# A change to a kernel

A Trainium2 kernel in raw Bass. Each change is traced through the code before it is run; then its result is given, and at the end why.

## The inputs

From the reference program:

~~~python
D_MODEL = 2048
BATCH = 1
SEQ = 512
DEPTH = 1
PLE_DIM = 256
D_FF = 4 * D_MODEL
MIX_WIDTH = D_MODEL
HG_WIDTH = MIX_WIDTH // 2
HG_HEAD_DIM = 128
HG_HEADS = HG_WIDTH // HG_HEAD_DIM
GLA_WIDTH = MIX_WIDTH - HG_WIDTH
GLA_HEADS = 4
GLA_DV = GLA_WIDTH // GLA_HEADS
GLA_DK = GLA_DV // 2
GLA_KEY_WIDTH = GLA_HEADS * GLA_DK
GLA_GATE_RANK = 16
GLA_GATE_NORM = 16.0
CONV_WIDTH = 4
CHUNK = 64
EPS = 1e-6
SPLIT_POINTS = (
    HG_WIDTH,
    2 * HG_WIDTH,
    3 * HG_WIDTH,
    4 * HG_WIDTH,
    4 * HG_WIDTH + GLA_KEY_WIDTH,
    4 * HG_WIDTH + 2 * GLA_KEY_WIDTH,
    4 * HG_WIDTH + 2 * GLA_KEY_WIDTH + GLA_WIDTH,
    4 * HG_WIDTH + 2 * GLA_KEY_WIDTH + 2 * GLA_WIDTH,
)
IN_WIDTH = 4 * HG_WIDTH + 2 * GLA_KEY_WIDTH + 2 * GLA_WIDTH + GLA_GATE_RANK
CONV_CH = 2 * GLA_KEY_WIDTH + GLA_WIDTH
kernel_name = "hgrn2_gla_parallel_hybrid"
_drawn_inputs = setup_inputs
def setup_inputs(seed: int = 0) -> dict:
    key = jax.random.key(seed)
    ks = jax.random.split(key, 24)
    f32 = jnp.float32
    def nrm(k, shape, scale):
        return jax.random.normal(k, shape, f32) * scale
    def gain(k, shape):
        return 1.0 + 0.02 * jax.random.normal(k, shape, f32)
    return {
        "x": nrm(ks[0], (BATCH, SEQ, D_MODEL), 1.0),
        "p": nrm(ks[1], (DEPTH, BATCH, SEQ, PLE_DIM), 1.0),
        "g_mix": gain(ks[2], (DEPTH, D_MODEL)),
        "w_in": nrm(ks[3], (DEPTH, D_MODEL, IN_WIDTH), D_MODEL ** -0.5),
        "lb_logits": nrm(ks[4], (DEPTH, HG_WIDTH), 1.0),
        "g_hg_norm": gain(ks[5], (DEPTH, HG_WIDTH)),
        "conv_w": nrm(ks[6], (DEPTH, CONV_WIDTH, CONV_CH), CONV_WIDTH ** -0.5),
        "w_gla_gate": nrm(ks[7], (DEPTH, GLA_GATE_RANK, GLA_KEY_WIDTH), GLA_GATE_RANK ** -0.5),
        "b_gla_gate": nrm(ks[8], (DEPTH, GLA_KEY_WIDTH), 0.1),
        "g_gla_norm": gain(ks[9], (DEPTH, GLA_WIDTH)),
        "w_out": nrm(ks[10], (DEPTH, MIX_WIDTH, D_MODEL), MIX_WIDTH ** -0.5),
        "g_mlp": gain(ks[11], (DEPTH, D_MODEL)),
        "w_up": nrm(ks[12], (DEPTH, D_MODEL, D_FF), D_MODEL ** -0.5),
        "w_down": nrm(ks[13], (DEPTH, D_FF, D_MODEL), D_FF ** -0.5),
        "g_ple": gain(ks[14], (DEPTH, D_MODEL)),
        "w_pg": nrm(ks[15], (DEPTH, D_MODEL, D_MODEL), D_MODEL ** -0.5),
        "w_pp": nrm(ks[16], (DEPTH, PLE_DIM, D_MODEL), PLE_DIM ** -0.5),
        "g_final": gain(ks[17], (D_MODEL,)),
    }
def setup_inputs(seed=0):
    import zlib
    import numpy as np
    out = dict(_drawn_inputs(seed))
    spreads = {}
    factors = {'g_mix': 2.698,
     'g_hg_norm': 88.39,
     'w_gla_gate': 4.88,
     'b_gla_gate': 41.476,
     'g_gla_norm': 93.001,
     'g_mlp': 11.916,
     'g_ple': 200.0,
     'g_final': 22.337,
     'p': 8.0,
     'w_pg': 8.0,
     'w_pp': 8.0}
    for name, (base, spread) in spreads.items():
        noise = np.random.default_rng([zlib.crc32(name.encode()), seed]).standard_normal(out[name].shape)
        drawn = base * np.exp(spread * noise) if base else spread * noise
        out[name] = __import__('jax').numpy.asarray(drawn.astype(out[name].dtype))
    for name, factor in factors.items():
        out[name] = (out[name] * factor).astype(out[name].dtype)
    return out
~~~

## The kernel

This version passes the check below. Parts that the changes do not touch are left out, as marked.

~~~python
import math
from contextlib import ExitStack
import concourse.bass as bass
from concourse import mybir
F32 = mybir.dt.float32
F32R = mybir.dt.float32r
BF16 = mybir.dt.bfloat16
U8 = mybir.dt.uint8
ALU = mybir.AluOpType
ACT = mybir.ActivationFunctionType
ds = bass.ds
P = 128
S = 512
NT = S // P
D = 2048
KT = D // P
HG_HEADS, GLA_HEADS = 8, 4
HEADS = HG_HEADS + GLA_HEADS
HG_W = HG_HEADS * P
GLA_KW = GLA_HEADS * P
GLA_W = GLA_HEADS * 2 * P
RANK = 16
IN_W = 4 * HG_W + 2 * GLA_KW + 2 * GLA_W + RANK
FF = 4 * D
PLE = 256
EPS = 1e-6
GATE_NORM = 16.0
CONV = 4
# ... lines 29 to 34 stand in the diff
SPLIT = 8
PARTS = 4
PART_AT = {1: (0, 0), 4: (0, 1), 6: (0, 2), 8: (1, 0), 9: (0, 3), 10: (1, 1), 12: (1, 2), 14: (1, 3)}
BEHIND = 6
FIRST_BANK = 6
AFTER = 3
ALPHA_AT = 10
COL_Q, COL_F, COL_I, COL_G = 0, HG_W, 2 * HG_W, 3 * HG_W
COL_GQ = 4 * HG_W
COL_GK = COL_GQ + GLA_KW
COL_GV = COL_GK + GLA_KW
COL_GR = COL_GV + GLA_W
COL_CODE = IN_W - P
HG_UNITS, GLA_UNITS = 4, 6
U_HG = 0
U_CODE = U_HG + HG_UNITS * HG_HEADS
U_GLA = U_CODE + 1
U_OUT = U_GLA + GLA_UNITS * GLA_HEADS
U_MLP = U_OUT + KT
CH = 8
PAIRS = CH // 2
CHUNKS = FF // P // CH
UPS = CHUNKS * CH
U_DOWN = U_MLP + UPS
OUT_BANKS = ((1, 0, 6, 7), (2, 3, 4, 5))
OUT_QUADS = KT // 4
HALF = S // 2
GROUPS = 2 * CHUNKS
PRODUCTS = 7
HUS = 2 * PRODUCTS
GATES = GROUPS * HUS
GATE_HUS = 9
ROUNDS = ((0, (0, 1, 2, 3)), (1, (0, 1, 2, 3)), (2, (0, 1, 2, 3)), (3, (0, 1)), (3, (2, 3)))
LAST = len(ROUNDS) - 1
QUADS = (0, 8, 4, 12)
FORM_AT = (0, 1, 3, 4, 5, 2, 6)
FORM_A11, FORM_A12, FORM_SUMS = 0, 1, 3
UP_PAIRS = UPS // 2
UP_SLOTS = PRODUCTS * UP_PAIRS
TSUM_AT = (0, 1, 2, 3, 0, 1, 2, 0)
V_CONV, V_MIX, V_MLP, V_PLE, V_FINAL = 0, 64, 80, 96, 112
W_HG, W_GLA, W_LB, W_BG = 0, 8, 16, 24
N_VEC2 = 28
Y_EARLY = 2
SIG_V, SIG_A = 4, 3
POOL_STEPS = 9 + 6 * LEVELS + 4 + 1
LEVEL_AT = [(3, 0), (3, 256), (4, 0), (4, 256), (5, 0), (5, 256), (6, 0)]
class Head:
    def __init__(self, kind, h):
        self.gla = kind == "gla"
        self.h = h
        self.H = HG_HEADS + h if self.gla else h
        self.vt = 2 if self.gla else 1
        self.units = GLA_UNITS if self.gla else HG_UNITS
        self.late = 5 if self.gla else 4
    def before(self, per_hg, per_gla):
        return per_hg * HG_HEADS + per_gla * self.h if self.gla else per_hg * self.h
    def sigmoid(self, what, j=0):
        if self.gla:
            return 2 * HG_HEADS + GLA_UNITS * self.h + (4 if what == "gate" else 0) + j
        return 2 * self.h + (1 if what == "gate" else 0)
    def operands(self):
        return self.sigmoid("conv", 1) if self.gla else self.sigmoid("key")
    def unit(self, j):
        return Unit(U_GLA + j, GLA_UNITS, self.h) if self.gla else Unit(U_HG + j, HG_UNITS, self.h)
class Unit:
    def __init__(self, first, per=0, i=0):
        self.first, self.per, self.i = first, per, i
        self.u = first + per * i
        self.slot = first % 2
        self.turn = first // 2 + per // 2 * i
    def next(self):
        return Unit(self.first + 1, self.per, self.i)
def build(nc, x, p, g_mix, w_in, lb_logits, g_hg_norm, conv_w, w_gla_gate, b_gla_gate, g_gla_norm,
          w_out, g_mlp, w_up, w_down, g_ple, w_pg, w_pp, g_final, out):
    x_tok = x[0].rearrange("(t q) d -> q t d", q=P)
    p_tok = p[0, 0].rearrange("(t q) d -> q t d", q=P)
    out_tok = out[0].rearrange("(t q) d -> q t d", q=P)
    w_in_k = w_in[0].rearrange("(k q) n -> q k n", q=P)
    w_out_k = w_out[0].rearrange("(k q) n -> q k n", q=P)
    w_up_k = w_up[0].rearrange("(k q) n -> q k n", q=P)
    w_down_k = w_down[0].rearrange("(k q) n -> q k n", q=P)
    w_pg_k = w_pg[0].rearrange("(k q) n -> q k n", q=P)
    w_pp_k = w_pp[0].rearrange("(k q) n -> q k n", q=P)
    h_dram = nc.dram_tensor("h_scratch", (4, P, 4, S), F32, kind="Internal").ap()
    forms_dram = nc.dram_tensor("forms_scratch", (CHUNKS, 2 * PRODUCTS, P, PAIRS, HALF), F32, kind="Internal").ap()
    ctx = ExitStack()
    with ctx:
        def sb(name, shape, dt=F32, stack=None):
            return (stack or ctx).enter_context(nc.sbuf_tensor(name, shape, dt))
        def sem(name):
            return ctx.enter_context(nc.semaphore(name))
# ... lines 127 to 137 stand in the diff
        vec2 = sb("vec2", [P, N_VEC2])
        lb_e = sb("lb_e", [P, HG_HEADS])
        lb_r = sb("lb_r", [P, HG_HEADS])
        lb = sb("lb", [P, HG_HEADS])
        minus_one_plus_lb = sb("minus_one_plus_lb", [P, HG_HEADS])
        one_col = sb("one_col", [P, 1])
        ln_scale_col = sb("ln_scale_col", [P, 1])
        ln_shift_col = sb("ln_shift_col", [P, 1])
        x_sum = sb("x_sum", [P, NT * NT])
# ... lines 147 to 153 stand in the diff
        w_gate = y[:, KT - 3, :]
        x_in = y[:, :, :].rearrange("q (t c) s -> q t (c s)", t=NT)
        def mx(name, shape, dt=F32):
            return sb(name, shape, dt, reg2)
        zf = mx("zf", [P, S])
        zq = mx("zq", [P, S])
        zv = mx("zv", [P, 2, S])
        kk = mx("kk", [P, S])
        b = mx("b", [P, S])
        tmp = mx("tmp", [P, 3, S])
        kl = mx("kl", [P, 4, 256])
        kk_back = mx("kk_back", [P, NT // 2, P])
        kd_back = mx("kd_back", [P, P])
        zv_back = mx("zv_back", [P, 2, NT // 2, P])
        ql = mx("ql", [P, 4, 256])
        conv_in = mx("conv_in", [P, CONV - 1 + S])
        masks = mx("masks", [P, LEVELS, 256], U8)
        mask_diag = mx("mask_diag", [P, S], U8)
        scan_mask = mx("scan_mask", [P, S], BF16)
        zg = mx("zg", [P, 2, S])
        ez = mx("ez", [P, S])
        norm = mx("norm", [P, 3, S])
        A = mx("A", [P, NT * S])
        V = mx("V", [P, NT, 2 * P])
        decay01 = mx("decay01", [P, 1])
        w_gate_h = mx("w_gate_h", [P, P])
        x_square = zg[:, 0, :]
        x_rs_diag = norm[:, 2, :]
        rows1 = norm[:, 0, 0:P]
        rows2 = norm[:, 1, 0:P]
        mask_f = V[:, 0:2, :].rearrange("q a c -> q (a c)")
        reg2.close()
        reg1.close()
        def at(name, offset, shape, dt=F32):
            return nc.alloc_sbuf_tensor_at(name, shape, dt, offset=offset)
        h = at("h", region1 + KT * D, [P, KT, S])
        region2 = region1 + 2 * KT * D
        araw = at("araw", region2, [P, 4, S])
        ring = at("ring", region1 + 4 * D, [P, 3, D])
        sums = at("sums", region2 + 11 * D, [P, 4, HALF])
        stage = at("stage", region2 + 4 * D, [P, PRODUCTS, 2, HALF], F32R)
# ... lines 195 to 202 stand in the diff
        tsum = at("tsum", region2 + 4 * D, [P, 4, 4, HALF])
        up_s3 = at("up_s3", region2 + 11 * D, [P, KT // 2, P])
        minus_a = rs_u[:, 0:HALF]
        x1 = at("x1", region1, [P, 4, S], F32R)
        x2 = at("x2", region2, [P, 12, S], F32R)
        x3 = at("x3", region0, [P, 16, S], F32R)
        out_row0 = at("out_row0", region1, [P, D])
        out_rows = at("out_rows", region2, [P, 3, D])
        gate_e = at("gate_e", region0 + 16 * D, [P, NT, S])
        gate_inv = at("gate_inv", region0 + 20 * D, [P, 2, S])
        pp = at("pp", region0 + 22 * D, [P, NT, S])
        g_out = at("g_out", region0 + 26 * D, [P, D])
        squares = at("squares", region0 + 30 * D, [P, S])
        p_in = at("p_in", region0 + 32 * D, [P, NT, PLE])
        pp_raw = at("pp_raw", region0 + 34 * D, [P, 2, S])
        p_hi = at("p_hi", region0 + 36 * D, [P, 2, S], F32R)
        p_lo = at("p_lo", region0 + 38 * D, [P, 2, S], F32R)
        bank = [ctx.enter_context(nc.psum_tensor(f"bank{i}", [P, S], F32)) for i in range(8)]
        rows_landed, gate_landed, p_landed = sem("rows_landed"), sem("gate_landed"), sem("p_landed")
        w11_landed, w12_landed, w21_landed, w22_landed = (
            sem("w11_landed"), sem("w12_landed"), sem("w21_landed"), sem("w22_landed"))
        form_landed = [sem(f"form_landed{j}") for j in range(PRODUCTS)]
        pg_landed = [sem(f"pg_landed{i}") for i in range(3)]
        pp_landed, g_landed, form_stored = sem("pp_landed"), sem("g_landed"), sem("form_stored")
        x_landed = [sem(f"x_landed{c}") for c in range(NT)]
        h_landed = sem("h_landed")
        out_stored = sem("out_stored")
        raw_landed = [sem("raw_landed0"), sem("raw_landed1")]
        mix_landed = sem("mix_landed")
        first_landed = [sem(f"first_landed{j}") for j in range(PARTS - 1)]
        first_hi, first_lo = sem("first_hi"), sem("first_lo")
        pool_step, vec_ps, vec_ready, lb_step, lb_exp = (
            sem("pool_step"), sem("vec_ps"), sem("vec_ready"), sem("lb_step"), sem("lb_exp"))
        w_hi_ready, w_lo_ready = sem("w_hi_ready"), sem("w_lo_ready")
        z_done, z_evac = sem("z_done"), sem("z_evac")
        u_hi_ready, u_lo_ready = sem("u_hi_ready"), sem("u_lo_ready")
        y_lo_ready = sem("y_lo_ready")
        u_read = sem("u_read")
        xT_ps = sem("xT_ps")
        x_squared, x_stat_step, x_stat_act = sem("x_squared"), sem("x_stat_step"), sem("x_stat_act")
        diag_ready, last_squared = sem("diag_ready"), sem("last_squared")
        stat_ps = sem("stat_ps")
        decay_act, decay_step = sem("decay_act"), sem("decay_step")
        b_ready = sem("b_ready")
        sig_step, sig_act = sem("sig_step"), sem("sig_act")
        gate_zeroed, alpha_w, alpha_ps, conv_step = (
            sem("gate_zeroed"), sem("alpha_w"), sem("alpha_ps"), sem("conv_step"))
        kk_turned = sem("kk_turned")
        diff_ready, exp_ready, level_ready = sem("diff_ready"), sem("exp_ready"), sem("level_ready")
        diag_done, scores_done, cross_done, vT_done = (
            sem("diag_done"), sem("scores_done"), sem("cross_done"), sem("vT_done"))
        diag_placed, level_placed, cross_placed, v_placed = (
            sem("diag_placed"), sem("level_placed"), sem("cross_placed"), sem("v_placed"))
        decay01_ready, cross_exp, cross_ready = sem("decay01_ready"), sem("cross_exp"), sem("cross_ready")
        o_done, osq_act, osq_ready, osq_ready_hg, norm_ps = (
            sem("o_done"), sem("osq_act"), sem("osq_ready"), sem("osq_ready_hg"), sem("norm_ps"))
        norm_step, norm_act = sem("norm_step"), sem("norm_act")
        y_step, y_ready = sem("y_step"), sem("y_ready")
        a_ready, sum_step, form_hi, form_lo = sem("a_ready"), sem("sum_step"), sem("form_hi"), sem("form_lo")
        h_turned, x_raw, x_step, xs_sum = sem("h_turned"), sem("x_raw"), sem("x_step"), sem("xs_sum")
        x22_hi, x22_ready = sem("x22_hi"), sem("x22_ready")
        xd_hi, xd_ready, xs_hi, xs_ready = sem("xd_hi"), sem("xd_ready"), sem("xs_hi"), sem("xs_ready")
        h_saved = [sem(f"h_saved{i}") for i in range(3)]
        h_back = [sem(f"h_back{b}") for b in range(4)]
        up_landed = [[sem(f"up_landed{i}{u}") for u in range(2)] for i in range(2)]
        up_hi_ready, up_lo_ready, up_sum, up_done = (
            sem("up_hi_ready"), sem("up_lo_ready"), sem("up_sum"), sem("up_done"))
        up_copied, up_added, up_relu = sem("up_copied"), sem("up_added"), sem("up_relu")
        out_done, out_added, mix_squared = sem("out_done"), sem("out_added"), sem("mix_squared")
        mlp_step, mlp_act = sem("mlp_step"), sem("mlp_act")
        half_hi, half_lo, half_done, first_done, added = (
            sem("half_hi"), sem("half_lo"), sem("half_done"), sem("first_done"), sem("added"))
        w_sum, t3_ready = sem("w_sum"), sem("t3_ready")
        xg_turned, xg_hi, xg_lo = sem("xg_turned"), sem("xg_hi"), sem("xg_lo")
        h_squared, rs_step, rs_act = sem("h_squared"), sem("rs_step"), sem("rs_act")
        gate_done, exp_done, inv_act, gate_step, pp_placed = (
            sem("gate_done"), sem("exp_done"), sem("inv_act"), sem("gate_step"), sem("pp_placed"))
        out_squared, gained = sem("out_squared"), sem("gained")
        last_gained = sem("last_gained")
        tok_step, tok_act, tok_scaled, tok_scaled_act = (
            sem("tok_step"), sem("tok_act"), sem("tok_scaled"), sem("tok_scaled_act"))
        def right(t, lv):
            return t.rearrange("q (n c) -> q n c", c=2 << lv)[:, :, 1 << lv:2 << lv]
        def left(t, lv):
            return t.rearrange("q (n c) -> q n c", c=2 << lv)[:, :, 0:1 << lv]
        def halves(t, lv):
            return t.rearrange("q (n c) -> q n c", c=1 << lv)
        def diag_blocks(lv=None):
            v = A[:, :].rearrange("q (i c) -> q i c", c=512)[:, :, 0:P]
            if lv is None:
                return v
            return v.rearrange("q i (n c) -> q i n c", c=2 << lv)[:, :, :, 1 << lv:2 << lv]
        def row(v, i):
            return v[:, i * P:(i + 1) * P]
        def tiles_of(t, odd):
            return t.rearrange("q (a b c) -> q b a c", b=2, c=P)[:, odd, :, :]
        def back(t):
            return t[:, :, ::-1]
        def left_of_tiles(t, lv, odd):
            v = t.rearrange("q (a b n c) -> q b a n c", b=2, n=P // (2 << lv), c=2 << lv)[:, odd, :, :, 0:1 << lv]
            return v[:, :, ::-1, ::-1] if odd else v
        def packed(t, lv, odd):
            v = t.rearrange("q (a n c) -> q a n c", n=P // (2 << lv), c=2 << lv)
            return v[:, :, :, 1 << lv:2 << lv] if odd else v[:, :, :, 0:1 << lv]
        def load_mix(engine):
            engine.dma_start(rows1[V_MIX:V_MIX + KT, :], g_mix[0].rearrange("(c q) -> c q", q=P)).then_inc(mix_landed, 16)
        def load_rows(engine):
            groups = [(rows2, at, n, g.rearrange("(c q) -> c q", q=P))
                      for at, n, g in ((W_LB, 8, lb_logits[0]), (W_HG, 8, g_hg_norm[0]), (W_GLA, 8, g_gla_norm[0]),
                                       (W_BG, 4, b_gla_gate[0]))]
            groups += [(rows1, V_CONV, 64, conv_w[0].rearrange("j (c q) -> (j c) q", q=P))]
            groups += [(rows1, at, KT, g.rearrange("(c q) -> c q", q=P))
                       for at, g in ((V_MLP, g_mlp[0]), (V_PLE, g_ple[0]), (V_FINAL, g_final))]
            for rows, at, n, src in groups:
                engine.dma_start(rows[at:at + n, :], src).then_inc(rows_landed, 16)
        def part_cols(j):
            return slice(j * D // PARTS, (j + 1) * D // PARTS)
        def group(G):
            return G // 2, G % 2
        def w_half(s):
            at = (s + 2) % 4
            return slice(at % 2 * 4 * HALF, (at % 2 + 1) * 4 * HALF), at // 2
        def hi_half(s):
            cols, at = w_half(s)
            return w_hi[:, at, cols]
        def lo_half(s):
            cols, at = w_half(s)
            return w_lo[:, at, cols]
        def r11(G):
            return ring[:, 0, :] if G else w_raw[:, 0, :]
        def r12(G):
            return ring[:, 1, :]
        def r21(G):
            return w_raw[:, 1, :]
        def r22(G):
            return w_raw[:, 0, :] if G % 2 else ring[:, 2, :]
        def r5(G):
            return ring[:, 2, :] if G % 2 else w_raw[:, 0, :] if G else raw2[:, 1, :]
        def raw_up(p, u):
            return raw2[:, u, :] if p % 2 else w_raw[:, 1 - u, :]
        def block_up(p, f, k):
            return raw_up(p, f).rearrange("q (i b m) -> q i b m", b=2, m=P)[:, :, k, :]
# ... lines 345 to 358 stand in the diff
            first, second = araw[:, 2 * (i % 2), :], araw[:, 2 * (i % 2) + 1, :]
            return first[:, 0:HALF], first[:, HALF:S], second[:, 0:HALF], second[:, HALF:S]
        def blocks_of_a(p):
            return araw[:, 2 * p % 4, :], araw[:, (2 * p + 1) % 4, :]
        def part(t, i):
            return t[:, i * 4 * HALF:(i + 1) * 4 * HALF]
        def block_of_h(b, t):
            return h[:, 4 * b:4 * b + 4, t * P:(t + 1) * P]
        def by_tile(ps):
            return ps.rearrange("q (k c) -> q k c", c=P)
        def turn_tile(n):
            return QUADS[n // 4] + n % 4
        def xg(n, lo):
            if n < 2:
                return x1[:, 2 * n + lo, :]
            if n < 8:
                return x2[:, 2 * n + lo - 4, :]
            return x3[:, 2 * (n - 8) + lo, :]
        def quad(q, i):
            return w_pg_k[:, QUADS[i]:QUADS[i] + 4, q * S:(q + 1) * S]
        def round_of(q, t):
            return q + (q == NT - 1 and t >= 2)
        def gate_clamped(q, t):
            return 5 * NT * q + ((1, 2, 7, 12) if q < NT - 1 else (1, 2, 11, 16))[t]
        def gate_added(q, t):
            return 5 * NT * q + ((6, 11, 16, 20) if q < NT - 1 else (6, 10, 15, 20))[t]
        def out_row(t):
            return out_rows[:, t - 1, :] if t else out_row0[:, :]
        def round_done(q, t):
            return sum(len(tiles) - 1 for _, tiles in ROUNDS[:round_of(q, t)]) + ROUNDS[round_of(q, t)][1].index(t) + 1
        def h_tile(k, t):
            return h[:, k, t * P:(t + 1) * P]
        def turn_bank(n):
            return bank[2 + n % 4 if n < 8 else (1, 0, 6, 7, 6, 7, 1, 3)[n - 8]]
        def place_in(r, pos):
            return pos if pos < 4 else pos - 1
        def half_unit_of(r, pos):
            z = place_in(r, pos)
            return (z + 4) % 8 if r == LAST - 1 else z
        def quad_of(r, pos):
            return NT * r + (place_in(r, pos) // 2 if r < LAST else place_in(r, pos) // 2 - 2)
        def split_of(r, pos):
            return gate_hu(r, pos) - (4 if r == LAST else 0)
        def gate_hu(r, pos):
            return GATES + GATE_HUS * r + pos
        block = ctx.enter_context(nc.Block())
        @block.sync
        def _(sp):
            def load_x(c):
                sp.dma_start(x_in[:, :, c * S:(c + 1) * S], x_tok[:, :, c * S:(c + 1) * S]).then_inc(x_landed[c], 16)
            def load(unit, src, k, at=0):
                if not isinstance(at, int):
                    sp.compute_val(at * 4)
                if not isinstance(unit.u, int) or unit.u >= 2:
                    sp.wait_ge(w_lo_ready, unit.u - 1)
                sp.dma_start(w_raw[:, unit.slot, :].rearrange("q (k m) -> q k m", k=k), src)\
                    .then_inc(raw_landed[unit.slot], 16)
            def load_hg(hd, j):
                col = (COL_F, COL_Q, COL_I, COL_G)[j] + hd.h * P
                load(hd.unit(j), w_in_k[:, :, ds(col, P)], KT, col)
            def load_out(n):
                q, i = n // OUT_QUADS, n % OUT_QUADS
                load(Unit(U_OUT + n), w_out_k[:, 4 * i:4 * i + 4, q * S:(q + 1) * S], 4)
            first = Head("hg", 0)
            def load_part(j):
                k, n = j * KT // PARTS, KT // PARTS
                sp.dma_start(w_raw[:, 0, part_cols(j)].rearrange("q (k m) -> q k m", k=n),
                             w_in_k[:, k:k + n, COL_F:COL_F + P])\
                    .then_inc(first_landed[j] if j < PARTS - 1 else raw_landed[0], 16)
            load_x(0)
            load_part(0)
            load_x(1)
            for j in range(1, PARTS):
                load_part(j)
            load_rows(sp)
            load_x(2)
            load_hg(first, 1)
            load_x(3)
            load_hg(first, 2)
            load_hg(first, 3)
# ... lines 439 to 471 left out
            def load_form(c, j):
                f = FORM_AT[j]
                sp.wait_ge(form_stored, 16 * PAIRS * (c + 1))
                sp.dma_start(forms[:, f, :, :].rearrange("q l (k s) -> q l k s", k=PAIRS).bitcast(F32),
# ... lines 476 to 498 left out
            for p in range(2, UP_PAIRS):
                sp.wait_ge(up_lo_ready, PRODUCTS * (p - 2) + 6)
                load_up(p, 1)
                sp.wait_ge(up_lo_ready, PRODUCTS * (p - 2) + 7)
# ... lines 503 to 505 left out
            last_pair = PRODUCTS * (UP_PAIRS - 1)
# ... lines 507 to 538 left out
            for G in range(GROUPS):
# ... lines 540 to 569 left out
                for j in range(4, PRODUCTS):
# ... lines 571 to 597 left out
        def _(pool):
# ... lines 599 to 610 left out
            step = 9
            for lv in range(LEVELS + 1):
# ... lines 613 to 619 left out
                pool.wait_ge(pool_step, step)
                pool.memset(m, 1.0).then_inc(pool_step, 1)
                pool.wait_ge(pool_step, step + 1)
                if diagonal:
# ... lines 624 to 627 left out
                    pool.wait_ge(pool_step, step + 3)
                    pool.tensor_copy(mask_diag[:], m).then_inc(pool_step, 1)
                    step += 4
# ... lines 631 to 637 left out
                pool.wait_ge(pool_step, step + 3)
# ... lines 639 to 644 left out
                pool.wait_ge(pool_step, step + 5)
                pool.tensor_copy(masks[:, lv, :], m).then_inc(pool_step, 1)
                step += 6
            pool.memset(conv_in[:, 0:CONV - 1], 0.0).then_inc(pool_step, 1)
            assert step + 1 == POOL_STEPS
# ... lines 650 to 668 left out
        def _(act):
            load_mix(act)
            act.preload_act_table_set("natural_log_exp_and_others")
            def split_hi(unit, done):
# ... lines 673 to 675 left out
                act.activation(w_hi[:, unit.slot, :], w_raw[:, unit.slot, :], ACT.Copy).then_inc(w_hi_ready, 1)
            def rms_ln_exp(buf, step, count, done, n):
                act.wait_ge(step, count)
# ... lines 679 to 790 left out
            def part_hi(u, j):
# ... lines 792 to 795 left out
                act.activation(w_hi[:, u, part_cols(j)], w_raw[:, u, part_cols(j)], ACT.Copy)\
# ... lines 797 to 805 left out
            for k in range(KT):
# ... lines 807 to 809 left out
                act.activation(u_hi[:, k, :], bank[2 + k % 6][:, :], ACT.Identity,
# ... lines 811 to 829 left out
            def split_y(tiles):
                for k in tiles:
                    act.activation(u_hi[:, k, :], y[:, k, :], ACT.Copy).then_inc(u_hi_ready, 1)
# ... lines 833 to 884 left out
            def up_hi(s):
                p, j = s // PRODUCTS, s % PRODUCTS
# ... lines 887 to 939 left out
            def forms_hi(p, sums_too=True):
# ... lines 941 to 944 left out
                act.activation(stage[:, FORM_A11, 0, :], a[0][:, 0:HALF], ACT.Copy).then_inc(form_hi, 1)
# ... lines 946 to 949 left out
            def copy_up(p, dst, bk, sign, kind=ACT.Copy):
                act.activation(dst, bank[bk + p % 2][:, 0:HALF], kind, scale=sign).then_inc(up_copied, 1)
            def last_copy(p):
                act.wait_ge(up_done, PRODUCTS * p + 7)
                copy_up(p, blocks_of_a(p)[0][:, HALF:S], 0, -1.0, ACT.Relu)
            def square_up(p):
                a1, a2 = blocks_of_a(p)
                act.wait_ge(up_added, 3 * p + 1)
                act.activation(a1[:, 0:HALF], a1[:, 0:HALF], ACT.Relu).then_inc(up_relu, 1)
# ... lines 959 to 965 left out
            def copies(p, j):
                a1, a2 = blocks_of_a(p)
                if j in (1, 3, 4, 5):
                    act.wait_ge(up_done, PRODUCTS * p + j)
                if j == 1:
# ... lines 971 to 976 left out
                    copy_up(p, a1[:, 0:HALF], 0, 1.0)
                    if p == 0:
                        x_sums_hi(7)
                if j == 3:
                    copy_up(p, a2[:, 0:HALF], 0, 1.0)
                if j == 4:
                    copy_up(p, a2[:, HALF:S], 4, -1.0)
# ... lines 984 to 1013 left out
            for s in range(UP_SLOTS):
                p, j = s // PRODUCTS, s % PRODUCTS
# ... lines 1016 to 1180 left out
        def _(v):
            def split_lo(unit):
                v.wait_ge(w_hi_ready, unit.u + 1)
                if isinstance(unit.u, int) and unit.u == U_CODE:
                    hi = w_hi[:, unit.slot, :].rearrange("q (k c) -> q k c", c=P)
# ... lines 1186 to 1189 left out
                v.tensor_tensor(w_lo[:, unit.slot, :], w_raw[:, unit.slot, :],
                                w_hi[:, unit.slot, :].bitcast(F32), ALU.subtract).then_inc(w_lo_ready, 1)
# ... lines 1192 to 1194 left out
            def mean_square(buf, ps, n, step):
                v.tensor_scalar(buf[0], ps, 1.0 / n, EPS, ALU.mult, ALU.add).then_inc(step, 1)
            def refine(buf, out_, step, n, done, count):
                v.wait_ge(done, count)
                v.tensor_tensor(buf[2], buf[1], buf[1], ALU.mult).then_inc(step, 1)
                v.wait_ge(step, n + 1)
                v.tensor_tensor(buf[2], buf[2], buf[0], ALU.mult).then_inc(step, 1)
                v.wait_ge(step, n + 2)
                v.tensor_scalar(buf[2], buf[2], -0.5, 1.5, ALU.mult, ALU.add).then_inc(step, 1)
                v.wait_ge(step, n + 3)
                v.tensor_tensor(out_, buf[1], buf[2], ALU.mult).then_inc(step, 1)
# ... lines 1206 to 1471 left out
            def part_lo(u, j):
# ... lines 1473 to 1477 left out
                v.tensor_tensor(w_lo[:, u, part_cols(j)], w_raw[:, u, part_cols(j)],
                                w_hi[:, u, part_cols(j)].bitcast(F32), ALU.subtract)\
# ... lines 1480 to 1483 left out
            for k in range(KT):
# ... lines 1485 to 1487 left out
                v.scalar_tensor_tensor(out=u_lo[:, k, :], in0=bank[2 + k % 6][:, :],
                                       scalar=vec1[:, V_MIX + k:V_MIX + k + 1],
                                       in1=u_hi[:, k, :].bitcast(F32), op0=ALU.mult,
# ... lines 1491 to 1531 left out
            def split_y(tiles):
                for k in tiles:
                    v.wait_ge(u_hi_ready, KT + k + 1)
                    v.tensor_tensor(u_lo[:, k, :], y[:, k, :], u_hi[:, k, :].bitcast(F32), ALU.subtract)\
# ... lines 1536 to 1582 left out
            def up_lo(s):
                p, j = s // PRODUCTS, s % PRODUCTS
                v.wait_ge(up_hi_ready, s + 1)
                v.tensor_tensor(by_tile(lo_half(s)), source_up(p, j), by_tile(hi_half(s).bitcast(F32)), ALU.subtract)                    .then_inc(up_lo_ready, 1)
            def up_sum_3(p):
# ... lines 1588 to 1593 left out
                if p:
                    v.wait_ge(up_lo_ready, PRODUCTS * (p - 1) + 4)
# ... lines 1596 to 1599 left out
            def up_sum_2(p):
                v.wait_ge(up_sum, 4 * p + 2)
                v.wait_ge(up_lo_ready, PRODUCTS * p + 1)
                v.scalar_tensor_tensor(out=block_up(p, 0, 0), in0=block_up(p, 1, 0), scalar=-1.0, in1=block_up(p, 0, 0),
                                       op0=ALU.mult, op1=ALU.subtract).then_inc(up_sum, 1)
            def up_sum_4(p):
                v.wait_ge(up_sum, 4 * p + 3)
                v.wait_ge(up_lo_ready, PRODUCTS * p + 2)
# ... lines 1608 to 1651 left out
            def row_sum(first, n, step, at):
                sums_of = x_sum[:, :].rearrange("q (a t) -> q a t", t=NT)[:, :, first:first + n]
                for i, width in enumerate((2, 1)):
                    if i:
                        v.wait_ge(step, at + i)
                    v.tensor_tensor(sums_of[:, 0:width, :], sums_of[:, 0:width, :], sums_of[:, width:2 * width, :], ALU.add)\
                        .then_inc(step, 1)
                v.wait_ge(step, at + 2)
            def row_mean(buf, first, n, step, at):
                row_sum(first, n, step, at)
                mean_square(buf, x_sum[:, first:first + n], D, step)
# ... lines 1663 to 1671 left out
            def forms_sum(p):
                a1, a2 = araw[:, 2 * p % 4, :], araw[:, (2 * p + 1) % 4, :]
                a11, a21, a12, a22 = a1[:, 0:HALF], a1[:, HALF:S], a2[:, 0:HALF], a2[:, HALF:S]
# ... lines 1675 to 1678 left out
                if p < UP_PAIRS - 1:
                    v.wait_ge(up_lo_ready, PRODUCTS * (p + 1) + 4)
# ... lines 1681 to 1688 left out
            def forms_lo(p):
                a1, a2 = araw[:, 2 * p % 4, :], araw[:, (2 * p + 1) % 4, :]
                v.wait_ge(form_hi, 3 * p + 1)
                v.tensor_tensor(stage[:, FORM_A11, 1, :], a1[:, 0:HALF], stage[:, FORM_A11, 0, :].bitcast(F32), ALU.subtract)
# ... lines 1693 to 1725 left out
            def add_products(u):
                j = u % PRODUCTS
                A = 2 if u // PRODUCTS % 2 == 0 else 0
# ... lines 1729 to 1731 left out
                b = 2 * cols + u // PRODUCTS % 2
                for t in range(2):
# ... lines 1734 to 1739 left out
                    if u < 2 * PRODUCTS and t == 0:
# ... lines 1741 to 1745 left out
            def add_up(p, which):
                a1, a2 = blocks_of_a(p)
                if which == 1:
                    v.wait_ge(up_copied, 5 * p + 1)
                    v.wait_ge(up_done, PRODUCTS * p + 2)
                    dst, src = a1[:, 0:HALF], bank[2 + p % 2][:, 0:HALF]
                elif which == 2:
                    v.wait_ge(up_copied, 5 * p + 4)
                    dst, src = a2[:, HALF:S], minus_a
                else:
                    v.wait_ge(up_copied, 5 * p + 2)
                    v.wait_ge(up_done, PRODUCTS * p + 6)
                    dst, src = a2[:, 0:HALF], bank[4 + p % 2][:, 0:HALF]
                v.tensor_tensor(dst, dst, src, ALU.add).then_inc(up_added, 1)
            for s in range(UP_SLOTS):
                p, j = s // PRODUCTS, s % PRODUCTS
# ... lines 1762 to 1840 left out
            def gate_add(q, t):
                n = NT * q + t
                e, inv = gate_e[:, t, :], gate_inv[:, t % 2, :]
                step = gate_added(q, t) - 4
                v.wait_ge(inv_act, 2 * n + 2)
                v.scalar_tensor_tensor(out=e, in0=e, scalar=1.0, in1=inv, op0=ALU.add, op1=ALU.mult).then_inc(gate_step, 1)
                v.wait_ge(gate_step, step + 1)
                v.scalar_tensor_tensor(out=e, in0=e, scalar=2.0, in1=inv, op0=ALU.subtract, op1=ALU.mult)\
                    .then_inc(gate_step, 1)
                v.wait_ge(gate_step, step + 2)
# ... lines 1851 to 1853 left out
                v.wait_ge(gate_step, step + 3)
# ... lines 1855 to 1938 left out
        def _(pe):
# ... lines 1940 to 1943 left out
            def wtiles(unit, k, m=0, cols=P):
                at = k * cols + m * P
                return w_hi[:, unit.slot, at:at + P], w_lo[:, unit.slot, at:at + P]
            def product(unit, r, bk, between=(), rows=range(KT), read=None):
# ... lines 1948 to 1950 left out
                for k in rows:
                    if k in between:
                        between[k]()
                    last = tri(bank[bk][:, :], *wtiles(unit, k), u_hi[:, k, :], u_lo[:, k, :], k == 0, k == KT - 1)
# ... lines 1955 to 2023 left out
            def first_iteration(hd):
                def step(j, k):
                    last = tri(bank[j][:, :], *wtiles(hd.unit(j), k), u_hi[:, k, :], u_lo[:, k, :], k == 0, k == KT - 1)
# ... lines 2027 to 2035 left out
                for k in range(KT):
                    parts(0, k)
                    pe.wait_ge(u_lo_ready, k + 1)
                    step(0, k)
# ... lines 2040 to 2047 left out
                    if k >= LAG:
                        parts(1, k - LAG)
                        step(1, k - LAG)
                for k in range(KT - LAG, KT):
                    parts(1, k)
                    step(1, k)
# ... lines 2054 to 2102 left out
            for k in range(KT):
                both = wtiles(Unit(U_CODE), k)[0]
                pe.matmul(bank[U_CODE % 2][:, :], both, u_hi[:, k, :], start=k == 0, stop=False)
                last_t = pe.matmul(bank[U_CODE % 2][:, :], both, u_lo[:, k, :], start=False, stop=k == KT - 1)
# ... lines 2107 to 2113 left out
            def out_step(q, i, t, k):
# ... lines 2115 to 2117 left out
                return tri(bank[OUT_BANKS[q % 2][t]][:, :], u_hi[:, y_at, rows], u_lo[:, y_at, rows],
                           w_hi[:, slot, at:at + S], w_lo[:, slot, at:at + S], y_at == 0, y_at == KT - 1)
# ... lines 2120 to 2194 left out
            def turns_of(q, i):
                if q == 3 and i == 3:
                    return {2: lambda: (turn_last(0), turn_last(1)), 3: lambda: turn_last(2)}
                first = {(2, 1): 0, (2, 2): 4, (3, 1): 8}[q, i] if (q, i) in ((2, 1), (2, 2), (3, 1)) else None
                return () if first is None else {t: (lambda n=first + t: turn_out(n)) for t in range(NT)}
# ... lines 2200 to 2204 left out
            def up_product(p, j, rows=range(KT // 2)):
                s = PRODUCTS * p + j
# ... lines 2207 to 2224 left out
                for i in rows:
# ... lines 2226 to 2228 left out
                    last_mm = tri(bank[bk][:, 0:HALF], whi[:, cols], wlo[:, cols], form_up(j, i, 0), form_up(j, i, 1),
# ... lines 2230 to 2242 left out
            for s in range(4, UP_SLOTS):
                up_product(s // PRODUCTS, s % PRODUCTS)
            def down_half(G, l):
# ... lines 2246 to 2251 left out
                if i == 0:
# ... lines 2253 to 2260 left out
                    free = 2 * PRODUCTS * G + (-14, -10, 2, -2, 6, 8, 10)[j]
                    if free > 0:
                        pe.wait_ge(added, free)
                for t in range(2):
                    for k in range(2):
                        at = (2 * i + k) * HALF + t * P
                        cols = slice(k * S, (k + 1) * S)
                        last = tri(bank[bk + t][:, :], forms[:, f, 0, at:at + P], forms[:, f, 1, at:at + P],
# ... lines 2269 to 2324 left out
            def turns(first):
                return {t: (lambda n=first + t: turn(n)) for t in range(NT)}
# ... lines 2327 to 2359 left out
~~~

## The check

Each version is built for the chip and then run in the instruction-level simulator with its race detector on. The run must end, and the outputs must be finite and agree with the reference within bounds. A version can fail by a data race, a semaphore race, a deadlock, NaN or inf, wrong values, a read of memory that it has not written, or a refusal by the build. The simulator fills memory that was never written with NaN and refuses most reads of bytes that still belong to an earlier tile.

## Change 1, to the kernel above

~~~diff
--- before.py
+++ after.py
@@ -29,6 +29,7 @@
 LEVELS = 7
 EXP_MAX = 85.0
 LN_SHIFT = 62
+SKEW = 4
 LN_MAX = 41.0
 EARLY = 3
 LAG = 8
@@ -127,11 +128,12 @@
         def tile(t, i):
             return t[:, ds(i, 1), :].rearrange("q o s -> q (o s)")
         region0 = -(-nc.sbuf_base // 64) * 64
-        u_hi = sb("u_hi", [P, KT, S], F32R)
+        u_hi = sb("u_hi", [P, KT, S + SKEW], F32R)[:, :, 0:S]
         u_lo = sb("u_lo", [P, KT, S], F32R)
         w_raw = sb("w_raw", [P, 2, D])
-        w_hi = sb("w_hi", [P, 2, D], F32R)
-        w_lo = sb("w_lo", [P, 2, D], F32R)
+        w_parts = sb("w_parts", [P, 2 * 2 * (D + 2 * SKEW) + 4 * SKEW], F32R)
+        w_hi = w_parts[:, 0:2 * (D + 2 * SKEW)].rearrange("q (s c) -> q s c", s=2)[:, :, 0:D]
+        w_lo = w_parts[:, 2 * (D + 2 * SKEW) + SKEW:4 * (D + 2 * SKEW) + SKEW].rearrange("q (s c) -> q s c", s=2)[:, :, 0:D]
         ident = sb("ident", [P, P])
         ones = sb("ones", [P, P])
         vec1 = sb("vec1", [P, P])
@@ -147,7 +149,7 @@
         x_rs = sb("x_rs", [P, 3, NT])
         rs_u = sb("rs_u", [P, S])
         reg1, reg2 = ExitStack(), ExitStack()
-        region1 = nc.sbuf_base
+        region1 = -(-nc.sbuf_base // 64) * 64
         y = sb("y", [P, KT, S], stack=reg1)
         inverse = y[:, KT - 2, :]
         code = y[:, KT - 1, :]
@@ -195,8 +197,9 @@
         tok = at("tok", region2 + 13 * D, [P, 3, NT])
         rs_neg = at("rs_neg", region2 + 13 * D + 64, [P, NT])
         rs_mlp = at("rs_mlp", region2 + 13 * D + 128, [P, 2, NT])
-        forms = at("forms", region0, [P, PRODUCTS, 2, 4 * HALF], F32R)
-        xs = at("xs", region0, [P, 2, 4, 2, 2, 2, HALF], F32R)
+        forms = at("forms", region0, [P, PRODUCTS, 8 * HALF + SKEW], F32R)[:, :, 0:8 * HALF]\
+            .rearrange("q f (l s) -> q f l s", l=2)
+        xs = at("xs", region0, [P, 2 * KT * (S + SKEW) + 8 * D], F32R)
         xd = at("xd", region1, [P, 2, KT // 2, 2, HALF], F32R)
         x11 = at("x11", region1 + KT * D, [P, KT // 2, 2, HALF], F32R)
         raw2 = at("raw2", region1 + KT * D + 8 * D, [P, 2, D])
@@ -345,14 +348,18 @@
         def source_up(p, j):
             return (block_up(p, 0, 0), block_up(p, 0, 1), block_up(p, 0, 0), up_s3[:, :, :], block_up(p, 1, 0),
                     block_up(p, 1, 1), block_up(p, 0, 1))[j]
+        def xs_pair(n):
+            first, step = n * (D + SKEW), KT * (S + SKEW) - n * SKEW
+            return xs[:, first:first + 2 * step].rearrange("q (a c) -> q a c", a=2)[:, :, 0:8 * HALF]
         def form_up(j, i, lo):
             if j == 0:
                 return x11[:, i, lo, :]
             if j in (1, 6):
                 return xd[:, 1 if j == 1 else 0, i, lo, :]
-            return xs[:, (j - 2) // 2, i // 2, j % 2, i % 2, lo, :]
+            first = ((j % 2 * 2 + i % 2) * 2 + lo) * HALF
+            return xs_pair(i // 2)[:, (j - 2) // 2, first:first + HALF]
         def x_sum_form(i, lo):
-            return xs[:, :, i // 2, :, i % 2, lo, :]
+            return xs_pair(i // 2).rearrange("q a (b c l s) -> q a b c l s", b=2, c=2, l=2)[:, :, :, i % 2, lo, :]
         def x_sum_of(i):
             return tsum[:, TSUM_AT[i], :, :].rearrange("q (a b) s -> q a b s", a=2)
         def blocks_of_x(i):
~~~

### Trace

1. The hunks, in order.
   - `SKEW = 4` is new.
   - `u_hi` gets rows of 516 elements, sliced back to 512. `w_hi` and `w_lo` become views of one tensor, `w_parts`.
   - `region1` is rounded up to 64 bytes, while `y` still comes from the allocator.
   - `forms` has a stride of 2052 elements per form. `xs` becomes one flat tensor at `region0`.
   - `xs_pair`, `form_up` and `x_sum_form` index that flat tensor. No semaphore, bank or wait changes.

2. Bounds of the weight views. `w_parts` has 2·2·(2048+8)+16 = 8240 elements. `w_hi` takes 0:4112, split as two rows of 2056 and cut to 2048. `w_lo` takes 4116:8228, also 4112 elements, which divides by 2. Slots lie at 0, 2056, 4116 and 6172, and each ends before the next begins. `w_half` gives columns 0:1024 or 1024:2048 of one slot. Nothing runs out of bounds, and the pads have no reader in the printed lines.

3. Bounds of `xs_pair(n)`. `first` = 2052n and `step` = 8256−4n. Half a=0 starts at 2052n: 0, 2052, 4104, 6156. Half a=1 starts at 8256+2048n: 8256, 10304, 12352, 14400, ending at 16448. The pre-cut slice for n=3 ends at 6156+16488 = 22644, below the tensor's 2·16·516+16384 = 32896. The a=0 parts end at 8204, inside `u_hi` (8256 elements); the a=1 parts fill `u_lo` exactly. No two pairs overlap.

4. Does the new index name the same element for writer and reader? Old strides inside a pair were 1024 for j%2, 512 for i%2 and 256 for lo. New `first` is ((j%2·2+i%2)·2+lo)·256. For j=3, i=5, lo=1 it is 1792, in pair 2, a=0. `x_sum_form(5,1)` splits 2048 as (b c l s) = (2,2,2,256) and picks c=1, l=1; b=1 gives 1024+512+256 = 1792. Writer and reader agree, and the write keeps three free dimensions (a, b, s).

5. Forms: f starts at 2052f, so 0, 2052, 4104, 6156, 8208, 10260, 12312, ending at 14360. Forms 0 to 3 fall on the a=0 halves exactly. Form 4 starts in the pad of `u_hi` and reaches 10256; form 5 crosses pairs 0 and 1 of a=1, and form 6 crosses pairs 1 and 2. Can the first form loads now hit a part of `xs` still read? Every product j=2..5 reads all i, thus all four pairs of its a half. Form 4 already needed a=1 free, which comes after product 5. The mapping of forms to the a halves is unchanged, so a gate at product granularity still covers the shift. The exact waits at lines 507 to 538 are left out.

6. Late overlays on the forms. `x3` row r starts at 512r. Row 8 (4096) now meets the last four elements of form 1 (ends 4100), and row 12 (6144) meets the tail of form 2 (ends 6152). `FORM_AT` reads form 3 at j=2 but form 2 at j=5, so row 12 would be exposed if gated only on form 3. Row 12 belongs to n=14 and row 8 to n=12. Row 8 already lay on form 2, so n=12 needs form 2 finished, and `xg` numbers the rows upward. If they are split in that order, n=14 follows it. The calls are left out, but the printed order helper gives no inversion.

7. `gate_e` (8192..10240) meets 12 elements of form 3's tail, and `gate_inv` (10240..) meets form 4's tail. Both already lay on forms read later (4 and 5). `pp` and `g_out` already lay on form 6, the last one read. These additions are implied by the old dependencies.

8. `w_raw` now starts at element 8256+8192 = 16448, with slot 1 at 18496. `p_in` (16384..17408) meets the tail of `u_lo`, which is dead then, and slot 0. `p_hi` (18432..) now touches the last 64 elements of slot 0. `p_hi` is computed from `p_in`, whose load needed slot 0 free already, so that is ordered. `p_lo` ends at 20480, below `w_parts` at 20544, so the weight halves are not hit.

9. `xs` over `u_hi` during the handover. Pair 1, a=0 starts at 2052, and `u_hi` tile 3 covers 1548..2060, so a pair now reaches into a tile of the previous four. Could the out projection still read that tile? The only printed write call, `x_sums_hi(7)`, comes after an `up_done` wait, and matmuls complete in program order by the Trainium skill's TensorE page. The up products follow the out projection on that queue. For the omitted earlier sums no line can be checked; a lower tile is normally read earlier.

10. `region1` against `y`. After rs_u the base may be up to 63 bytes below `region1`. `h` then starts slightly above the end of `y`, not inside it. `xd` and `ring` lie over `y` after it has been split into `u_hi` and `u_lo`. The shift only moves overlays up together, so their mutual offsets remain.

11. Space, in bytes. `u_hi` 33024, `u_lo` 32768, `w_raw` 16384, `w_parts` 32960: 115136. `ident`, `ones`, `vec1` 1536; `vec2` 112; four lb tensors 128; three columns 12; `x_sum` 64; `x_rs` 48; `rs_u` 2048: total 119084. `y` is 32768 and the mix tensors sum to 60688, so the peak is 212540. The SBUF page of the Trainium skill leaves 224−16, about 208 KiB. Unpadded there are 452 bytes left. With each tensor rounded to 64 bytes the sums become 119424 and 93568, together 212992. So it comes to about the limit, with hardly any room. The later phase ends at 119424+65536+26624+144 = 211728, lower.

12. Operand legality: the views keep F32R, unit inner step and partition dim 0. Offsets are multiples of 4 bytes. The form load keeps an l stride of 1024. A flattening over the slot axis of `w_hi` would break, but all printed uses index the slot first.

13. Weighing: no step finds a certain fault. The riskiest new access is `x3` row 12 over form 2's tail, closed by the earlier row 8 needing form 2 as well. The tightest point is space, which adds up to no more than the limit. The forecast is a pass, with a refusal for space as the main alternative.

Verdict before the run: it passes the check (chance of passing: 77 in 100).

### Result

The version passed the check. It also gave the right result on a Trainium2 chip.

## Why change 1 passed

A near version was refused by the build:

~~~text
AssertionError: ran out of SBUF while allocating tensor w_gate_h (dt.float32[128, 128]); need 512B, have 412B (base=228932, top=229344)
  line 2361, in kernel: build(nc, *args)
  line 181, in build: w_gate_h = mx("w_gate_h", [P, P])
  line 159, in mx: return sb(name, shape, dt, reg2)
  line 125, in sb: return (stack or ctx).enter_context(nc.sbuf_tensor(name, shape, dt))
~~~

From that version to this one:

~~~diff
--- before.py
+++ after.py
@@ -130,5 +130,5 @@
         region0 = -(-nc.sbuf_base // 64) * 64
         u_hi = sb("u_hi", [P, KT, S + SKEW], F32R)[:, :, 0:S]
-        u_lo = sb("u_lo", [P, KT, S + SKEW], F32R)[:, :, 0:S]
+        u_lo = sb("u_lo", [P, KT, S], F32R)
         w_raw = sb("w_raw", [P, 2, D])
         w_parts = sb("w_parts", [P, 2 * 2 * (D + 2 * SKEW) + 4 * SKEW], F32R)
@@ -200,5 +200,5 @@
         forms = at("forms", region0, [P, PRODUCTS, 8 * HALF + SKEW], F32R)[:, :, 0:8 * HALF]\
             .rearrange("q f (l s) -> q f l s", l=2)
-        xs = at("xs", region0, [P, 2, 4, 8 * HALF + SKEW], F32R)
+        xs = at("xs", region0, [P, 2 * KT * (S + SKEW) + 8 * D], F32R)
         xd = at("xd", region1, [P, 2, KT // 2, 2, HALF], F32R)
         x11 = at("x11", region1 + KT * D, [P, KT // 2, 2, HALF], F32R)
@@ -349,4 +349,7 @@
             return (block_up(p, 0, 0), block_up(p, 0, 1), block_up(p, 0, 0), up_s3[:, :, :], block_up(p, 1, 0),
                     block_up(p, 1, 1), block_up(p, 0, 1))[j]
+        def xs_pair(n):
+            first, step = n * (D + SKEW), KT * (S + SKEW) - n * SKEW
+            return xs[:, first:first + 2 * step].rearrange("q (a c) -> q a c", a=2)[:, :, 0:8 * HALF]
         def form_up(j, i, lo):
             if j == 0:
@@ -355,7 +358,7 @@
                 return xd[:, 1 if j == 1 else 0, i, lo, :]
             first = ((j % 2 * 2 + i % 2) * 2 + lo) * HALF
-            return xs[:, (j - 2) // 2, i // 2, first:first + HALF]
+            return xs_pair(i // 2)[:, (j - 2) // 2, first:first + HALF]
         def x_sum_form(i, lo):
-            return xs[:, :, i // 2, 0:8 * HALF].rearrange("q a (b c l s) -> q a b c l s", b=2, c=2, l=2)[:, :, :, i % 2, lo, :]
+            return xs_pair(i // 2).rearrange("q a (b c l s) -> q a b c l s", b=2, c=2, l=2)[:, :, :, i % 2, lo, :]
         def x_sum_of(i):
             return tsum[:, TSUM_AT[i], :, :].rearrange("q (a b) s -> q a b s", a=2)
~~~

The change could most easily have broken on SBUF space. `w_gate_h` is the last tensor of the mixing phase, stacked above `y` and all the permanent buffers. The near version was refused there: base=228932, top=229344, 512 B needed, 412 B left, so it was 100 B short.

The allocation that differs is `u_lo`. The near version gave it `S + SKEW` columns, 16·4·4 = 256 B more per partition. This version keeps `u_lo = sb("u_lo", [P, KT, S], F32R)`. By reckoning, `w_gate_h` then starts at 228676 or a little above and ends at most 156 B under the top. The change adds 256 B for `u_hi` and 192 B for `w_parts`, 448 B in all. The near version added 704 B, where about 604 B were free. The `at(...)` views allocate at fixed offsets after `reg1` and `reg2` close and do not enter this peak.

With `u_lo` unpadded, `xs_pair` maps the first half to 2052n and the second to 8256+2048n, ending at 16448, the end of `u_lo`. Writer and reader both use it.

The deciding rule, the allocator's top, comes from the message. The skill's SBUF page gives only about 208 KiB usable.

The trace in hindsight. The forecast was right. Step 11 decided it by adding up the space, yet its margin is off.
- Step 11: "Unpadded there are 452 bytes left". By the message's base and top, at most 156 B are left. Its case of 64-byte rounding falls too: 228932 is no multiple of 64.
- Step 11: "26624+144=211728". `rs_mlp` ends at 128+32 = 160, giving 211744.
- Step 5: "Form 4 starts in the pad of `u_hi`". Element 8208 lies in tile 15 (7740..8252); the pad is 8252..8256.

Steps 5, 6 and 9 rested on left-out waits or calls; step 9's "normally read earlier" is a guess. The pass settles the doubt about space, and for this run the overlay orders.

To carry over. When padding is added to several persistent SBUF buffers, add the peak in bytes up to the last stacked tensor and compare the growth with the free bytes below the allocator's real top, since one more padded buffer of 256 B decided this case.
